# A change to a kernel

A Trainium2 kernel in raw Bass. Each change is traced through the code before it is run; then its result is given, and at the end why.

## The inputs

From the reference program:

~~~python
D_MODEL = 1024
BATCH = 1
SEQ = 256
DEPTH = 1
DEC_BATCH = 8
DEC_SEQ = 1
PAST_LEN = 2048
PAGE_SIZE = 128
A_HEADS = 8
QK_NOPE = 64
QK_ROPE = 32
V_DIM = 64
Q_LORA = 384
KV_LORA = 256
ROPE_BASE = 10000.0
Q_BLOCK = 128
ATTN_SCALE = (QK_NOPE + QK_ROPE) ** -0.5
S_HEADS = 16
S_HEAD_DIM = 64
D_INNER = S_HEADS * S_HEAD_DIM
S_GROUPS = 2
D_STATE = 128
CONV_W = 4
CONV_CH = D_INNER + 2 * S_GROUPS * D_STATE
CHUNK = 128
N_EXPERTS = 64
TOP_K = 6
N_EXP_GROUPS = 8
TOPK_GROUPS = 4
F_EXPERT = 256
F_SHARED = 256
ROUTE_SCALE = 2.5
EPS = 1e-6
IN_SPLITS = (Q_LORA, KV_LORA, QK_ROPE, D_INNER, CONV_CH, S_HEADS, D_MODEL, D_MODEL)
D_IN = Q_LORA + KV_LORA + QK_ROPE + D_INNER + CONV_CH + S_HEADS + 2 * D_MODEL
kernel_name = 'hybrid_mla_ssd_moe_step'
~~~

The reference program's inputs, by name, type and shape:

~~~text
x_prompt: float32 [1, 256, 1024]
x_sample: float32 [8, 1, 1024]
cache_ckv: float32 [1, 160, 128, 256]
cache_kpe: float32 [1, 160, 128, 32]
state_conv: float32 [1, 8, 3, 1536]
state_ssm: float32 [1, 8, 16, 64, 128]
page_table: int32 [8, 16]
c_prompt: float32 [1, 1024]
c_sample: float32 [8, 1024]
w_ada: float32 [1, 1024, 6144]
b_ada: float32 [1, 6144]
g_pre_mix: float32 [1, 1024]
g_post_mix: float32 [1, 1024]
g_pre_ffn: float32 [1, 1024]
g_post_ffn: float32 [1, 1024]
w_in: float32 [1, 1024, 5296]
g_q_a: float32 [1, 384]
w_q_b: float32 [1, 384, 768]
g_kv_a: float32 [1, 256]
w_uk: float32 [1, 256, 8, 64]
w_uv: float32 [1, 256, 8, 64]
w_o_attn: float32 [1, 512, 1024]
conv_w: float32 [1, 4, 1536]
conv_b: float32 [1, 1536]
dt_bias: float32 [1, 16]
a_log: float32 [1, 16]
d_skip: float32 [1, 16]
g_ssd: float32 [1, 1024]
w_o_ssd: float32 [1, 1024, 1024]
w_out: float32 [1, 1024, 1024]
w_router: float32 [1, 1024, 64]
b_router: float32 [1, 64]
w_gate_e: float32 [1, 64, 1024, 256]
w_up_e: float32 [1, 64, 1024, 256]
w_down_e: float32 [1, 64, 256, 1024]
w_gate_s: float32 [1, 1024, 256]
w_up_s: float32 [1, 1024, 256]
w_down_s: float32 [1, 256, 1024]
~~~

## The kernel

This version passes the check below. Parts that the changes do not touch are left out, as marked.

~~~python
from contextlib import ExitStack
import numpy as np
import concourse.bass as bass
from concourse import mybir
F32 = mybir.dt.float32
I32 = mybir.dt.int32
U32 = mybir.dt.uint32
ALU = mybir.AluOpType
ACT = mybir.ActivationFunctionType
AX = mybir.AxisListType
P = 128
D = 1024
KD = D // P
TP, TS = 256, 8
T = TP + TS
ROWS = 1 + TS
NH, NOPE, ROPE, VD = 8, 64, 32, 64
QH = NOPE + ROPE
QL, KVL = 384, 256
SCALE = QH ** -0.5
# ... lines 21 to 35 left out
SH, SP_, NS, SG = 16, 64, 128, 2
DI = SH * SP_
# ... lines 38 to 42 left out
NE, TOPK, NG, TOPG, FE = 64, 6, 8, 4, 256
EPG = NE // NG
ROUTE = 2.5
EPS = 1e-6
BIG = 1e30
NT = 3
TILE_ROWS = (128, 128, 8)
LB = 64
HB = LB // 2
# ... lines 52 to 58 left out
AT_ROWS = HI - 4 * 4 * D
AT_X = AT_ROWS - 4 * 2 * D
# ... lines 61 to 64 left out
EW = GU + 2 * D
# ... lines 66 to 88 left out
for _name, _n in (("ident", P), ("ones", P), ("causal_t", P), ("before", P), ("mask", P), ("cos", T), ("sin", T),
                  ("eps", 1), ("valid", NT), ("later", NBLK - NE),
                  ("count", MAXOVER), ("same_head", NH), ("code", NT), ("parity", 2), ("pair", NE // 2)):
# ... lines 92 to 99 stand in the diff
            return stack.enter_context(nc.semaphore(name))
        def sb(name, shape, dt=F32, stack=top):
            return stack.enter_context(nc.sbuf_tensor(name, shape, dt))
        bank = top.enter_context(nc.psum_tensor("bank", [P, 8, 512], F32))
# ... lines 104 to 115 left out
        row_of = place("row_of", [P, 4, D], AT_ROWS)
        x_rows = place("x_rows", [P, 2, D], AT_X)
# ... lines 118 to 129 left out
        def pcol(name, lo=0, n=None):
# ... lines 131 to 135 left out
        ident, ones, eps = ccol("ident"), ccol("ones"), ccol("eps")
# ... lines 137 to 145 left out
        def link(ins):
            order["dve"] += 1
            ins.then_inc(dve_order, 1)
            nc.vector.wait_ge(dve_order, order["dve"])
        def store(eng, dst, src):
            eng.dma_start(dst, src).then_inc(stored, 16)
# ... lines 152 to 165 left out
        def act_square(n, src, tiles, at=0):
            nc.scalar.activation(sq[:, at:at + tiles, :], src, ACT.Square).then_inc(squares_ready, 1)
        def pe_norm(n, tiles, b, at=0):
# ... lines 169 to 172 left out
        def act_root(n, dim, b):
# ... lines 174 to 176 left out
            nc.scalar.activation(root[:, :], bank[:, b, 0:T], ACT.Sqrt, bias=eps, scale=1.0 / dim).then_inc(root_ready, 1)
# ... lines 178 to 203 left out
        with ExitStack() as mix:
# ... lines 205 to 234 left out
            with ExitStack() as ph:
# ... lines 236 to 307 left out
                with nc.Block() as block:
# ... lines 309 to 439 left out
                    def _(act):
# ... lines 441 to 446 left out
                        act.activation(w2[:, :], w1[:, :], ACT.Exp, scale=-1.0).then_inc(exp_dt, 1)
# ... lines 448 to 454 left out
                        for t, (kind, i) in enumerate(tiles[n_dve:]):
                            act.wait_ge(win_done, n_dve + t + 1)
                            dst = {"z": gate_z, "ga": gate_a, "gb": gate_b}[kind]
# ... lines 458 to 463 left out
            with att_in:
# ... lines 465 to 501 left out
                with ExitStack() as ph:
# ... lines 503 to 515 left out
                    HH = NH // 2
# ... lines 517 to 523 left out
                    with nc.Block() as block:
# ... lines 525 to 538 left out
                        def _(act):
# ... lines 540 to 546 left out
                            def off_part(half):
                                act.wait_ge(s_done, half + 1)
                                act.copy(s[:, half * HH:(half + 1) * HH, P:2 * P], pair_scores(half)[:, :, 0:P]).then_inc(off_ready, 1)
                            def exps(half):
                                act.wait_ge(max_ready1, half + 1)
                                for hd in range(half * HH, (half + 1) * HH):
                                    act.activation(s[:, hd, 0:P], s[:, hd, 0:P], ACT.Exp, bias=mx[:, hd, 0:1], scale=SCALE,
                                                   accum_out=sm[:, hd, 0:1])
                                    ins = act.activation(s[:, hd, P:], s[:, hd, P:], ACT.Exp, bias=mx[:, hd, 1:2], scale=SCALE,
                                                         accum_out=sm[:, hd, 1:2])
# ... lines 557 to 565 left out
                        def _(pe):
# ... lines 567 to 589 left out
                            for half in range(2):
                                pe.wait_ge(k_took, (half + 1) * HH)
# ... lines 592 to 611 left out
                            def turn_probs(half):
                                pe.wait_ge(prob_ready, half + 1)
# ... lines 614 to 642 left out
                        def _(dve):
# ... lines 644 to 652 left out
                            def largest(half):
                                hs = slice(half * HH, (half + 1) * HH)
                                dve.wait_ge(s_done, half + 1)
                                link(dve.tensor_tensor(s[:, hs, 0:P], own_scores(half), mask, ALU.add))
                                dve.tensor_reduce(mx[:, hs, 0], s[:, hs, 0:P], AX.X, ALU.max)
                                dve.wait_ge(off_ready, half + 1)
                                link(dve.tensor_tensor(s[:, hs, 2 * P:], pair_scores(half)[:, :, P:], mask, ALU.add))
                                link(dve.tensor_reduce(mx[:, hs, 1], s[:, hs, P:], AX.X, ALU.max))
                                dve.tensor_scalar(mx[:, hs, :], mx[:, hs, :], -SCALE, None, ALU.mult).then_inc(max_ready1, 1)
                            def normalise(half):
                                hs = slice(half * HH, (half + 1) * HH)
                                dve.wait_ge(exp_done, half + 1)
# ... lines 665 to 689 left out
                with ExitStack() as ph:
# ... lines 691 to 726 left out
                    with nc.Block() as block:
# ... lines 728 to 735 left out
                        def _(pe):
# ... lines 737 to 807 left out
                            pe.transpose(bank[0:TS, 0, P:2 * P], total[:, :], ident).then_inc(stats_done, 1)
                            weigh(TS - 1)
                            pe.wait_ge(new_ready, 1)
                            pe.transpose(bank[:, 2, 0:TS], wfull[:, :, :].rearrange("p g h -> p (g h)"), ident[0:TS, 0:TS]).then_inc(wt_done, 1)
# ... lines 812 to 841 left out
                        def _(act):
                            for b in range(TS):
# ... lines 844 to 847 left out
                                act.activation(prob[b % 2][:, :], bank[:, 4 + b % 2, :], ACT.Exp, bias=neg_max[:, b:b + 1],
                                               scale=SCALE, accum_out=total[:, b:b + 1]).then_inc(exp5, 1)
# ... lines 850 to 855 left out
                        def _(dve):
# ... lines 857 to 899 left out
                            dve.tensor_tensor(wn[:, :, 0:NH], ex5[:, 4:5, :].to_broadcast([TS, TS, NH]),
                                              ident[0:TS, 0:TS].unsqueeze(2).to_broadcast([TS, TS, NH]), ALU.mult).then_inc(new_ready, 1)
# ... lines 902 to 929 left out
            with ExitStack() as ph:
                NC, HG = TP // CH, SH // SG
# ... lines 932 to 970 left out
                with nc.Block() as block:
# ... lines 972 to 987 left out
                    def _(pe):
                        def outers(pair):
                            pe.wait_ge(xs_took, 1)
                            pe.wait_ge(bm_ready, 1)
                            if pair:
                                pe.wait_ge(st_ready, 2 * pair)
# ... lines 994 to 1053 left out
                        pe.transpose(bank[0:4 * KD, 0, P:2 * P], vec[:, :, :].rearrange("p a k -> p (a k)"), ident).then_inc(tm_done, 1)
# ... lines 1055 to 1098 left out
                    def _(act):
# ... lines 1100 to 1118 left out
                        def prompt_squares(g):
                            act.wait_ge(gated, g + 1)
                            act.activation(squares[g], o_ssd[:, 4 * g:4 * g + 4, 0:TP], ACT.Square).then_inc(squares_ready, 1)
# ... lines 1122 to 1142 left out
                    def _(dve):
# ... lines 1144 to 1161 left out
                        def weigh_state(g):
                            hs = slice(g * HG, (g + 1) * HG)
# ... lines 1164 to 1167 left out
                        def weigh_out(g):
                            hs = slice(g * HG, (g + 1) * HG)
# ... lines 1170 to 1175 left out
                        def final_state(g):
                            hs = slice(g * HG, (g + 1) * HG)
# ... lines 1178 to 1181 left out
                            dve.tensor_tensor(hf[:, hs, :], hf[:, hs, :], got[1], ALU.add).then_inc(h_ready6, 1)
# ... lines 1183 to 1260 left out
            with ExitStack() as ph:
# ... lines 1262 to 1266 left out
                with nc.Block() as block:
# ... lines 1268 to 1271 left out
                    def _(sp):
# ... lines 1273 to 1275 left out
                        sp.dma_start(x_rows[:, :, :], io["x_rows"]).then_inc(rows_loaded, 16)
                        sp.wait_ge(vec_stored, 16)
                        sp.dma_start(row_of[:, :, :].rearrange("p a d -> p (a d)"), vec_rows.to_broadcast([P, 4 * D])).then_inc(rows_loaded, 16)
# ... lines 1279 to 1309 left out
                    def _(act):
                        act.activation(out_sq, out_sq, ACT.Square).then_inc(squares_s, 1)
                        act.wait_ge(sums_s, 1)
                        act.activation(roots[:, :, TP:T], bank[:, 6, 0:SG * TS].rearrange("p (g b) -> p g b", g=SG), ACT.Sqrt, bias=eps,
                                       scale=1.0 / (DI // SG)).then_inc(rooted_s, 1)
# ... lines 1315 to 1347 left out
        choice_rows = nc.dram_tensor("choice_rows", [T * TOPK, D], F32, kind="Internal").ap()
        with ExitStack() as moe:
# ... lines 1350 to 1357 left out
            tok_f = sb("tok_f", [P, NE // 2], stack=moe)
            hs = sb("hs", [P, 2, T], stack=moe)
# ... lines 1360 to 1364 left out
            slot_b = sb("slot_b", [P, EW], stack=moe)
            xg = [sb(f"xg{i}", [P, D], stack=moe) for i in range(2)]
# ... lines 1367 to 1396 left out
            with ExitStack() as ph:
# ... lines 1398 to 1408 left out
                notg = sb("notg", [P, NT, NG], stack=ph)
                one_c = sb("one_c", [P, NE], stack=ph)
                key = sb("key", [P, NT, NE], stack=ph)
                listed_f = sb("listed_f", [P, 2 * HB], stack=ph)
                listed_p = sb("listed_p", [P, 2 * HB, 2], stack=ph)
# ... lines 1414 to 1419 left out
                dummy = sb("spare", [P, 1], stack=ph)
# ... lines 1421 to 1427 stand in the diff
                ss_ready, rooted, x1_ready, h2_ready, tr_done, tr_took, srow_done, srow_took = (
# ... lines 1429 to 1434 left out
                with nc.Block() as block:
                    @block.sync
                    def _(sp):
                        sp.dma_start(w_r[:, :, :], io["w_units"][U_SDN, :, 2 * D:2 * D + KD * NE].rearrange("p (k e) -> p k e", k=KD)
                                     ).then_inc(w_r_in, 16)
# ... lines 1440 to 1451 left out
                    @block.gpsimd
# ... lines 1453 to 1458 stand in the diff
                        pool.dma_start(tok_rows[TP:T, :], rows_s[:, :]).then_inc(rows_stored, 16)
                        pool.wait_ge(h2_ready, 2)
# ... lines 1461 to 1466 stand in the diff
                    @block.tensor
                    def _(pe):
# ... lines 1469 to 1513 left out
                        pe.wait_ge(w_r_in, 16)
# ... lines 1515 to 1534 left out
                        pe.transpose(bank[0:NE, 5, 256 + P:256 + P + TS], key[0:TS, 1, :], ident[0:TS, 0:TS]).then_inc(key_done, 1)
# ... lines 1536 to 1539 left out
                        pe.matmul(bank[NE:2 * NE, 4, 0:P], key[:, 2, :], ident, start=True, stop=True).then_inc(key_done, 1)
# ... lines 1541 to 1550 left out
                    def _(act):
                        def square(i, src):
                            act.activation(junk, src, ACT.Square, accum_out=ss[:, i:i + 1]).then_inc(ss_ready, 1)
                            act.wait_ge(ss_ready, i + 1)
                            act.activation(rt[:, i:i + 1], ss[:, i:i + 1], ACT.Sqrt, bias=eps, scale=1.0 / D).then_inc(rooted, 1)
                        def sample_root(n):
                            act.wait_ge(s_summed, n + 1)
                            act.activation(root_s[:, :], sum_s[:, :], ACT.Sqrt, bias=eps, scale=1.0 / D).then_inc(s_rooted, 1)
# ... lines 1559 to 1562 left out
                        act.activation(sqs[:, :, :].rearrange("p k t -> p (k t)"), bank[:, 5, 0:KD * TS], ACT.Square).then_inc(sqs_ready, 1)
# ... lines 1564 to 1569 left out
                        act.activation(sqs[:, :, :], x1_s[:, :, :], ACT.Square).then_inc(sqs_ready, 1)
# ... lines 1571 to 1592 left out
                    def _(dve):
# ... lines 1594 to 1599 left out
                        def residual(j):
# ... lines 1601 to 1604 left out
                            dve.tensor_tensor(x_rows[:, j, :], h2[:, j, :], x_rows[:, j, :], ALU.add).then_inc(x1_ready, 1)
                            dve.wait_ge(x1_ready, j + 1)
                        def modulate(j):
# ... lines 1608 to 1611 left out
                            dve.tensor_tensor(h2[:, j, :], h2[:, j, :], row_of[:, 2, :], ALU.add).then_inc(h2_ready, 1)
# ... lines 1613 to 1616 left out
                        def sample_scale(n, src, gain_s, plus, dst, done):
# ... lines 1618 to 1621 left out
                            dve.tensor_tensor(dst, tmp_s[:, :, :], plus, ALU.add).then_inc(done, 1)
# ... lines 1623 to 1702 left out
            with ExitStack() as ph:
                NPAIR, NYO = NE // 2, 2
# ... lines 1705 to 1710 left out
                yo = [flat_sq[:, i * D:(i + 1) * D] for i in range(NYO)]
                wgt = sb("wgt", [P, NT, NE], stack=ph)
                e2 = sb("e2", [TS, NE], stack=ph)
                need = sb("need", [P, NT], stack=ph)
                cnt = sb("cnt", [1, NE], stack=ph)
                comb = sb("comb", [P, NCOMB], stack=ph)
# ... lines 1717 to 1723 stand in the diff
                wcol = sb("wcol", [P, NT, 1], stack=ph)
                w_sd = sb("w_sd", [P, 2, D], stack=ph)
                blocks = sb("blocks", [1, MAXOVER], I32, stack=ph)
                owners = sb("owners", [1, MAXOVER], I32, stack=ph)
# ... lines 1728 to 1734 stand in the diff
                assert nc.sbuf_base <= AT_SAMP
                pick = halves[0:1, 0:MAXOVER * (NBLK - NE)].rearrange("p (n b) -> p n b", n=MAXOVER)
                spare = slot_b[:, 0:2 * D].bitcast(I32)
                tab2_e, tab2_g = spare[0:LB, 0:NBLK - NE], spare[0:LB, NBLK - NE:2 * (NBLK - NE)]
                tab2_s = spare[0:LB, 2 * (NBLK - NE):3 * (NBLK - NE)]
# ... lines 1740 to 1753 stand in the diff
                ht_done, ht_ready, y_ready = sem("ht_done", ph), sem("ht_ready", ph), sem("y_ready", ph)
                comb_done, wgt_ready, wrow_done, w_ready = (sem("comb_done", ph), sem("wgt_ready", ph), sem("wrow_done", ph),
                                                            sem("w_ready", ph))
                cnt_done, over_ready, w6_ready, spread_done, wc_ready = (sem("cnt_done", ph), sem("over_ready", ph), sem("w6_ready", ph),
                                                                         sem("spread_done", ph), sem("wc_ready", ph))
# ... lines 1759 to 1765 left out
                taken2, dve_order2 = sem("taken2", ph), sem("dve_order2", ph)
# ... lines 1767 to 1772 stand in the diff
                def overflow(eng):
                    eng.wait_ge(over_ready, 1)
                    return eng.value_load(over[0:1, 0:1], min_val=0, max_val=MAXOVER)
                with nc.Block() as block:
                    @block.sync
                    def _(sp):
                        sp.dma_start(comb[:, :], io["comb"]).then_inc(comb_in, 16)
                        for e in range(NE):
# ... lines 1781 to 1786 left out
                            if e == SHARED_AT - 4:
                                sp.dma_start(w_sd[:, :, :], io["w_units"][U_SDN, :, 0:2 * D].rearrange("p (k c) -> p k c", k=2)
                                             ).then_inc(w_sd_in, 16)
                        more = overflow(sp)
                        with sp.If(more > 0):
                            sp.wait_ge(listed, 1)
                            with sp.Fori(0, more) as n:
                                e = sp.value_load(owners[0:1, bass.ds(n, 1)], min_val=0, max_val=NE - 1)
                                sp.dma_start(gu_at[0], io["w_e"][bass.ds(e, 1)].rearrange("a p c -> (a p) c")[:, 0:GU]).then_inc(w_in2, 16)
                                sp.dma_start(dn_at[0], io["w_e"][bass.ds(e, 1)].rearrange("a p c -> (a p) c")[:, GU:EW]).then_inc(w_in2, 16)
# ... lines 1797 to 1803 stand in the diff
                        sp.wait_ge(y_done, 3)
                        store(sp, io["y"][TP:T, :], y_s)
                        sp.wait_ge(stored, n_stored[0])
                    @block.gpsimd
                    def _(pool):
                        def scatter_samples(q):
                            pool.wait_ge(y_ready, 2 * q + 2)
                            pool.indirect_dma_start(choice_rows,
                                                    bass.IndirectOffsetOnAxis(ap=tab_s[:, q:q + 1].bitcast(U32), axis=0),
                                                    yo[q % NYO][0:LB, :], None, bounds_check=T * TOPK - 1,
                                                    oob_is_err=False).then_inc(y_out[q % NYO], 16)
                        for q in range(NPAIR):
                            if q + AHEAD < NPAIR:
                                gather(pool, q + AHEAD)
                            if q >= 2:
                                scatter_samples(q - 2)
# ... lines 1820 to 1828 stand in the diff
                                blk = pool.value_load(blocks[0:1, bass.ds(n, 1)], min_val=0, max_val=NBLK - NE - 1)
                                e = pool.value_load(owners[0:1, bass.ds(n, 1)], min_val=0, max_val=NE - 1)
                                pool.tensor_copy(gi[:, :], tab2_g[:, bass.ds(blk, 1)]).then_inc(idx2, 1)
                                pool.tensor_copy(si[:, :], tab2_s[0:HB, bass.ds(blk, 1)]).then_inc(idx2, 1)
                                pool.tensor_copy(ti[:, :], tok2[:, bass.ds(blk, 1)]).then_inc(idx2, 1)
                                pool.tensor_copy(wcol[:, :, :], wgt[:, :, bass.ds(e, 1)]).then_inc(idx2, 1)
                                pool.wait_ge(idx2, 4 * n + 4)
                                pool.sem_inc(pool_order, 1)
                                pool.indirect_dma_start(xg[0][0:LB, :], None, tok_rows,
# ... lines 1838 to 1850 left out
                    def _(pe):
                        def turn_half(q, h):
                            pe.wait_ge(x_in[q % AHEAD], 16 * (q // AHEAD + 1))
                            if 2 * q + h:
                                pe.wait_ge(xt_ready, 2 * q + h)
                            for i in range(KD // 2):
                                k = KD // 2 * h + i
                                mm = pe.transpose(bank[:, 5, i * P:(i + 1) * P], xg[q % AHEAD][:, k * P:(k + 1) * P], ident)
                            mm.then_inc(xt_done, 1)
                        def down_half(q, h, b):
# ... lines 1861 to 1867 stand in the diff
                                    for l in range(2):
                                        lo = l * LB + e % 2 * HB
                                        mm = pe.matmul(bank[lo:lo + HB, b, :], ht[e % 4][:, k, l * HB:(l + 1) * HB],
                                                       dn_w[e % SLOTS][:, k, h * 512:(h + 1) * 512], start=(k == 0), stop=(k == 1))
                            mm.then_inc(half_done, 1)
                        def combine(n):
# ... lines 1874 to 1876 left out
                            for l in range(2):
                                at = slice(l * LB, (l + 1) * LB)
                                mm = pe.matmul(bank[:, 2 * l + h, :], wmat[q % 2][at, :], yo[q % NYO][at, h * 512:(h + 1) * 512],
                                               start=(q == 0), stop=(q == NPAIR - 1))
                            mm.then_inc(comb_done, 1)
# ... lines 1882 to 1890 left out
                        def counts():
                            for i, tiles in enumerate(((0, 1), (2,))):
# ... lines 1893 to 1896 left out
                        def spread_weights():
                            pe.wait_ge(comb_in, 16)
                            pe.wait_ge(w6_ready, 1)
                            pe.matmul(bank[0:TS * TOPK, 7, 2 * P:2 * P + TOPK], spread, w6[:, :], start=True, stop=True).then_inc(spread_done, 1)
                        def sample_rows(n):
                            for i in range(2):
# ... lines 1903 to 1908 stand in the diff
                            for k in range(2):
                                pe.matmul(bank[:, 2 * j + h, :], hs[:, k, j * P:(j + 1) * P], w_sd[:, k, h * 512:(h + 1) * 512],
# ... lines 1911 to 1913 left out
                        for e in range(NE):
                            pe.wait_ge(gu_in[e % SLOTS], 16 * (e // SLOTS + 1))
                            pe.wait_ge(xt_ready, e // 2 * 2 + 2)
# ... lines 1917 to 1937 left out
                            if e == 10:
                                pe.wait_ge(wc_ready, 1)
# ... lines 1940 to 1943 left out
                            if e == 9:
# ... lines 1945 to 1950 stand in the diff
                            for k in range(2):
# ... lines 1952 to 1956 left out
                        down_half(NPAIR - 1, 0, 6)
                        down_half(NPAIR - 1, 1, 5)
                        combine(NE - 2)
                        combine(NE - 1)
                        with pe.If(more > 0):
# ... lines 1962 to 1971 left out
                            with pe.Fori(0, more) as n:
# ... lines 1973 to 1993 left out
                                for h in range(2):
                                    for k in range(2):
                                        for l in range(2):
                                            mm = pe.matmul(bank[l * LB:l * LB + HB, 6 - h, :], ht[0][:, k, l * HB:(l + 1) * HB],
# ... lines 1998 to 2002 left out
                                for h in range(2):
                                    for l in range(2):
                                        at = slice(l * LB, (l + 1) * LB)
                                        mm = pe.matmul(bank[:, 4 + 2 * l + h, :], wmat[0][at, :], yo[0][at, h * 512:(h + 1) * 512],
                                                       start=True, stop=True)
                                mm.then_inc(comb_done2, 1)
# ... lines 2009 to 2020 stand in the diff
                        def rows_half(n):
# ... lines 2022 to 2025 left out
                            act.copy(xt[q % 2][:, KD // 2 * h:KD // 2 * (h + 1), :], bank[:, 5, :].rearrange("p (k n) -> p k n", n=P)
                                     ).then_inc(xt_ready, 1)
# ... lines 2028 to 2038 left out
                        with act.If(more > 0):
                            act.wait_ge(comb_done, NE)
                            with act.Fori(0, more) as n:
# ... lines 2042 to 2044 left out
                                act.activation(sg[0][:, :], bank[0:LB, 4, 0:FE], ACT.Silu).then_inc(sg_ready2, 1)
# ... lines 2046 to 2061 stand in the diff
                            q, h = n // 2, n % 2
                            dve.wait_ge(half_done, n + 1)
                            if q >= NYO:
                                dve.wait_ge(comb_done, 2 * (q - NYO) + h + 1)
                                dve.wait_ge(y_out[q % NYO], 16 * (q // NYO))
                            dve.tensor_copy(yo[q % NYO][:, h * 512:(h + 1) * 512], bank[:, b, :]).then_inc(y_ready, 1)
                        def weights():
                            valid = ccol("valid")
                            link(dve.tensor_tensor(wgt[:, :, :], chosen[:, :, :], score[:, :, :], ALU.mult))
                            link(dve.tensor_reduce(need[:, :], wgt[:, :, :], AX.X, ALU.add))
# ... lines 2072 to 2085 left out
                        def weight_matrix(q):
# ... lines 2087 to 2089 left out
                            if q >= 2:
                                dve.wait_ge(comb_done, 2 * (q - 2) + 2)
                            dve.scalar_tensor_tensor(wmat[q % 2][:, :], iota, tok_f[:, q:q + 1], bank[:, 7, P:2 * P],
                                                     ALU.is_equal, ALU.mult).then_inc(w_ready, 1)
                        def count_blocks():
# ... lines 2095 to 2098 left out
                            for r in range(1, ROUNDS):
                                ins = dve.tensor_scalar(behind[:, (r - 1) * NE:r * NE], cnt[:, :], float(r * HB), None, ALU.is_gt)
                            link(ins)
                            link(dve.tensor_tensor_scan(behind_n[:, :], one_r[:, :], behind[:, :], 0.0, ALU.mult, ALU.add))
                            dve.tensor_copy(over[:, :], behind_n[:, NBLK - NE - 1:]).then_inc(over_ready, 1)
                        def spread_out():
# ... lines 2105 to 2111 stand in the diff
                                dve.wait_ge(ht_done, e - 1)
                            dve.tensor_tensor(hh[e % 2][:, :], sg[e % 2][:, :], bank[LB:2 * LB, 4, 0:FE], ALU.mult).then_inc(hh_ready, 1)
# ... lines 2114 to 2124 left out
                            if 1 <= e <= TOPK:
                                weight_of(e - 1)
                            elif e == TOPK + 1:
                                count_blocks()
                            elif e == 9:
                                spread_out()
                            elif 12 <= e < 20:
# ... lines 2132 to 2137 stand in the diff
                        half_out(NE - 1, 5)
                        with dve.If(more > 0):
# ... lines 2140 to 2176 left out
                            with dve.Fori(0, more) as n:
# ... lines 2178 to 2181 left out
                                dve.scalar_tensor_tensor(wmat[0][:, :], iota, ti[:, 0:1], bank[:, 7, P:2 * P],
                                                         ALU.is_equal, ALU.mult).then_inc(w_ready2, 1)
                                dve.wait_ge(y_done2, n + 1)
                                for l in range(2):
                                    for h in range(2):
                                        at = slice(l * LB, l * LB + HB)
                                        ins = dve.tensor_copy(yo[0][at, h * 512:(h + 1) * 512], bank[at, 6 - h, :])
                                ins.then_inc(y_ready2, 1)
                                dve.wait_ge(comb_done2, n + 1)
                                dve.tensor_copy(y_more, bank[:, 4:8, :]).then_inc(taken2, 1)
# ... lines 2192 to 2206 stand in the diff
    return w.reshape(k, P, n, c).transpose(2, 1, 0, 3)
# ... lines 2208 to 2210 left out
def lay_out(i):
# ... lines 2212 to 2216 left out
    a["x_rows"] = xs[0:TP].reshape(2, P, D).transpose(1, 0, 2)
# ... lines 2218 to 2220 left out
    at = np.cumsum([0, QL, KVL, ROPE, DI, CC, SH, D, D])
    part = [w[:, at[n]:at[n + 1]] for n in range(8)]
    half = ROPE // 2
# ... lines 2224 to 2255 left out
        lo, hi = PARAMS[name]
# ... lines 2257 to 2263 left out
    lo = PARAMS["heads"][0]
# ... lines 2265 to 2269 left out
def constants():
    con = np.zeros((P, NCON), np.float32)
    def put(name, v):
        lo, hi = CONSTS[name]
# ... lines 2274 to 2280 left out
    half = ROPE // 2
    place = np.concatenate([np.arange(TP), np.full(TS, PAST)]).astype(np.float32)
    inv = (np.float32(10000.0) ** (-np.arange(half, dtype=np.float32) / half)).astype(np.float32)
# ... lines 2284 to 2287 left out
    put("later", np.arange(NBLK - NE)[None, :])
    put("count", np.arange(1, MAXOVER + 1)[None, :])
    put("same_head", r[:, None] % 32 == np.arange(NH)[None, :])
    tok = np.array([0, TP, P])[None, :] + r[:, None]
    put("valid", (np.arange(NT)[None, :] != 1) | (r[:, None] < TS))
    put("code", NOWHERE + 1 - 8 * tok)
    put("parity", r[:, None] % 2 == np.arange(2)[None, :])
    put("pair", r[:, None] % NE // 2 == np.arange(NE // 2)[None, :])
    comb = np.zeros((P, NCOMB), np.float32)
    comb[:, 0:P] = r[None, :] + P * (r[:, None] >= LB)
    pair = np.arange(TS * TOPK)
# ... lines 2299 to 2305 stand in the diff
    from concourse.bass_utils import run_bass_kernel_spmd
# ... lines 2307 to 2325 left out
~~~

## The check

Each version is built for the chip and then run in the instruction-level simulator with its race detector on. The run must end, and the outputs must be finite and agree with the reference within bounds. A version can fail by a data race, a semaphore race, a deadlock, NaN or inf, wrong values, a read of memory that it has not written, or a refusal by the build. The simulator fills memory that was never written with NaN and refuses most reads of bytes that still belong to an earlier tile.

## Change 1, to the kernel above

~~~diff
--- before.py
+++ after.py
@@ -92,8 +92,11 @@
     CONSTS[_name] = (_at, _at + _n)
     _at += _n
 NCON = _at
-NCOMB = P + TS * TOPK + TOPK + TS
+NCOMB = P + TS * TOPK + TOPK + TS + TS
 SHARED_AT = 24
+SHARED_S_AT = 40
+LAST_AT = 50
+SUMMED = LB + TS
 def build(nc, io):
     with ExitStack() as top:
         def sem(name, stack=top):
@@ -1421,7 +1424,7 @@
                 junk, part_s = flat_sq[:, 0:D], flat_sq[:, D:2 * D]
                 h2t = x
                 assert nc.sbuf_base <= AT_SAMP
-                w_r_in, cleared = sem("w_r_in", ph), sem("cleared", ph)
+                w_r_in, cleared, rows_cleared = sem("w_r_in", ph), sem("cleared", ph), sem("rows_cleared", ph)
                 sp_done, part_took, t_done, ssum_done, sqs_ready, ones_done, s_summed, s_rooted, x1s_ready, h2s_ready = (
                     sem("sp_done", ph), sem("part_took9", ph), sem("t_done", ph), sem("ssum_done", ph), sem("sqs_ready", ph),
                     sem("ones_done", ph), sem("s_summed", ph), sem("s_rooted", ph), sem("x1s_ready", ph), sem("h2s_ready", ph))
@@ -1453,6 +1456,8 @@
                     def _(pool):
                         for i in range(2):
                             pool.memset(xg[i][:, :], 0.0).then_inc(cleared, 1)
+                        pool.wait_ge(cleared, 1)
+                        pool.dma_start(choice_rows[TP * TOPK:T * TOPK, :], xg[0][0:TS * TOPK, :]).then_inc(rows_cleared, 16)
                         pool.wait_ge(h2_ready, 1)
                         pool.dma_start(tok_rows[0:P, :], h2[:, 0, :]).then_inc(rows_stored, 16)
                         pool.wait_ge(srow_took, 1)
@@ -1461,6 +1466,7 @@
                         pool.dma_start(tok_rows[P:TP, :], h2[:, 1, :]).then_inc(rows_stored, 16)
                         pool.wait_ge(cleared, 2)
                         pool.wait_ge(rows_stored, 48)
+                        pool.wait_ge(rows_cleared, 16)
                         pool.wait_ge(tab_ready, 1)
                         for e in range(2):
                             gather(pool, e)
@@ -1717,7 +1723,8 @@
                 w6 = sb("w6", [TS, TOPK], stack=ph)
                 picked_s = sb("picked_s", [TS * TOPK, TOPK], stack=ph)
                 wv_s = sb("wv_s", [TS * TOPK, 1], stack=ph)
-                wc_s = sb("wc_s", [TS * TOPK, TS], stack=ph)
+                wc_s = sb("wc_s", [SUMMED, TS], stack=ph)
+                w_last = sb("w_last", [LB, TS], stack=ph)
                 gi = sb("gi", [LB, 1], I32, stack=ph)
                 si = sb("si", [HB, 1], I32, stack=ph)
                 ti = sb("ti", [P, 1], stack=ph)
@@ -1728,7 +1735,8 @@
                 found = sb("found", [1, MAXOVER], stack=ph)
                 found_e = sb("found_e", [1, MAXOVER], stack=ph)
                 spare2 = sb("spare2", [P, 1], stack=ph)
-                sums = sb("sums", [P, NT], stack=ph)
+                sums = sb("sums", [P, 5], stack=ph)
+                rest_of = sb("rest_of", [P, 2], stack=ph)
                 inv = sb("inv", [P, NT], stack=ph)
                 on_s = slice(LB, LB + TS)
                 rows_t = flat_x[on_s, 0:2 * D].rearrange("p (j d) -> p j d", j=2)
@@ -1740,14 +1748,15 @@
                 tok2_i, tok2_j = spare[:, 3 * (NBLK - NE):4 * (NBLK - NE)], spare[:, 4 * (NBLK - NE):5 * (NBLK - NE)]
                 tok2 = slot_b[:, 5 * (NBLK - NE):6 * (NBLK - NE)]
                 more_f = slot_b[:, 6 * (NBLK - NE):6 * (NBLK - NE) + (ROUNDS - 1) * HB].rearrange("p (r b) -> p r b", b=HB)
-                cr_s = slot_b[0:TS * TOPK, 2 * D:3 * D]
+                cr_s = w_sd[0:SUMMED, 0, :]
                 y_s = slot_b[on_s, 2 * D:3 * D]
                 y = slot_b[:, 3 * D:5 * D].rearrange("p (j d) -> p j d", j=2)
                 y_more = slot_b[:, 3 * D:5 * D].rearrange("p (b c) -> p b c", b=4)
                 junk = slot_b[:, 5 * D:6 * D]
                 iota, spread = comb[:, 0:P], comb[0:TS, P:P + TS * TOPK]
                 rank_of, place_of = (comb[0:TS * TOPK, P + TS * TOPK:P + TS * TOPK + TOPK],
-                                     comb[0:TS * TOPK, P + TS * TOPK + TOPK:])
+                                     comb[0:TS * TOPK, P + TS * TOPK + TOPK:P + TS * TOPK + TOPK + TS])
+                samples = comb[0:LB, P + TS * TOPK + TOPK + TS:]
                 comb_in, w_sd_in = sem("comb_in", ph), sem("w_sd_in", ph)
                 y_out = [sem(f"y_out{i}", ph) for i in range(NYO)]
                 xt_ready, sg_ready, hh_ready = sem("xt_ready", ph), sem("sg_ready", ph), sem("hh_ready", ph)
@@ -1767,6 +1776,8 @@
                 listed, list_order, more_ready, more_done = (sem("listed", ph), sem("list_order", ph), sem("more_ready", ph),
                                                              sem("more_done", ph))
                 scattered, rows_in = sem("scattered", ph), sem("rows_in", ph)
+                shs_done, shs_took, last_done, last_ready = sem("shs_done", ph), sem("shs_took", ph), sem("last_done", ph), sem("last_ready", ph)
+                half_scaled, rest_ready = sem("half_scaled", ph), sem("rest_ready", ph)
                 sum_done, inv_in, inv_rooted, y_done = (sem("sum_done", ph), sem("inv_in", ph),
                                                         sem("inv_rooted", ph), sem("y_done", ph))
                 rowt_done, rowt_took, act_order = sem("rowt_done", ph), sem("rowt_took", ph), sem("act_order", ph)
@@ -1797,7 +1808,8 @@
                                 sp.wait_ge(y_done2, n + 1)
                                 sp.sem_inc(sp_order, 1)
                         sp.wait_ge(scattered, 1)
-                        sp.dma_start(cr_s, choice_rows[TP * TOPK:T * TOPK, :]).then_inc(rows_in, 16)
+                        sp.wait_ge(shs_took, 4)
+                        sp.dma_start(cr_s[0:TS * TOPK, :], choice_rows[TP * TOPK:T * TOPK, :]).then_inc(rows_in, 16)
                         for j in range(2):
                             sp.wait_ge(y_done, j + 1)
                             store(sp, io["y"][j * P:(j + 1) * P, :], y[:, j, :])
@@ -1820,9 +1832,8 @@
                             if q == NPAIR // 2:
                                 more = overflow(pool)
                         scatter_samples(NPAIR - 2)
-                        scatter_samples(NPAIR - 1)
-                        for half in range(NYO):
-                            pool.wait_ge(y_out[half], 16 * NPAIR // NYO)
+                        pool.wait_ge(y_out[0], 16 * (NPAIR // 2))
+                        pool.wait_ge(y_out[1], 16 * (NPAIR // 2 - 1))
                         with pool.If(more > 0):
                             pool.wait_ge(listed, 1)
                             with pool.Fori(0, more) as n:
@@ -1861,7 +1872,9 @@
                             pe.wait_ge(ht_ready, 2 * q + 2)
                             for e in (2 * q, 2 * q + 1):
                                 pe.wait_ge(dn_in[e % SLOTS], 16 * (e // SLOTS + 1))
-                            if 2 * q + h:
+                            if b == 5:
+                                pe.wait_ge(xt_ready, NE)
+                            elif 2 * q + h:
                                 pe.wait_ge(y_ready, 2 * q + h)
                             for k in range(2):
                                 for e in (2 * q, 2 * q + 1):
@@ -1903,6 +1916,19 @@
                                 k = 2 * (n % 4) + i
                                 mm = pe.transpose(bank[0:TS, 7, (2 + i) * P:(3 + i) * P], (samp[:, 2, k, :], x1_s[:, k, :])[n // 4], ident)
                             mm.then_inc(rowt_done, 1)
+                        def shared_rows(n):
+                            if n == 0:
+                                pe.wait_ge(w_sd_in, 16)
+                            for k in range(2):
+                                mm = pe.matmul(bank[on_s, 7, 256:512], hs[:, k, TP:T], w_sd[:, k, n * 256:(n + 1) * 256],
+                                               start=(k == 0), stop=(k == 1))
+                            mm.then_inc(shs_done, 1)
+                        def last_weights():
+                            for e in (NE - 2, NE - 1):
+                                lo = e % 2 * HB
+                                mm = pe.matmul(bank[lo:lo + HB, 7, 256:256 + TS], wgt[0:TS, 1, e:e + 1].to_broadcast([TS, HB]), ident[0:TS, 0:TS],
+                                               start=True, stop=True)
+                            mm.then_inc(last_done, 1)
                         def shared_down(n):
                             j, h = n // 2, n % 2
                             pe.wait_ge(w_sd_in, 16)
@@ -1945,6 +1971,12 @@
                                 spread_weights()
                             if 12 <= e < 20:
                                 sample_rows(e - 12)
+                            if SHARED_S_AT < e <= SHARED_S_AT + 4:
+                                pe.wait_ge(shs_took, e - SHARED_S_AT)
+                            if SHARED_S_AT <= e < SHARED_S_AT + 4:
+                                shared_rows(e - SHARED_S_AT)
+                            if e == LAST_AT:
+                                last_weights()
                             if e % 2:
                                 weight_rows(e // 2)
                             pe.wait_ge(hh_ready, e + 1)
@@ -2009,12 +2041,14 @@
                                 pe.wait_ge(added2, n + 1)
                                 pe.sem_inc(pe_order, 1)
                         pe.wait_ge(ht_ready, NE)
-                        for i, b in enumerate((4, 7)):
-                            for k in range(2):
-                                pe.matmul(bank[on_s, b, :], hs[:, k, TP:T], w_sd[:, k, i * 512:(i + 1) * 512], start=(k == 0), stop=False)
+                        pe.wait_ge(wc_ready, 1)
+                        pe.wait_ge(last_ready, 1)
                         pe.wait_ge(rows_in, 16)
                         for i, b in enumerate((4, 7)):
-                            mm = pe.matmul(bank[on_s, b, :], wc_s[:, :], cr_s[:, i * 512:(i + 1) * 512], start=False, stop=True)
+                            pe.matmul(bank[on_s, b, :], wc_s[:, :], cr_s[:, i * 512:(i + 1) * 512], start=True, stop=False)
+                        for i, b in enumerate((4, 7)):
+                            mm = pe.matmul(bank[on_s, b, :], w_last[:, :], yo[(NPAIR - 1) % NYO][0:LB, i * 512:(i + 1) * 512],
+                                           start=False, stop=True)
                         mm.then_inc(sum_done, 1)
                     @block.scalar
                     def _(act):
@@ -2046,16 +2080,21 @@
                                 act.wait_ge(added2, n + 1)
                                 act.sem_inc(act_order, 1)
                         act.activation(spare2[:, :], eps, ACT.Sqrt)
-                        act.wait_ge(comb_done, NE)
-                        def tail_root(n, at, acc):
-                            act.activation(junk[at, :].rearrange("p (a b) -> p a b", a=2), acc, ACT.Square,
-                                           accum_out=sums[at, n:n + 1]).then_inc(inv_in, 1)
-                            act.wait_ge(inv_in, n + 1)
-                            act.activation(inv[at, n:n + 1], sums[at, n:n + 1], ACT.Sqrt, bias=eps[at, :], scale=1.0 / D).then_inc(inv_rooted, 1)
-                        for j in range(2):
-                            tail_root(j, slice(0, P), bank[:, 2 * j:2 * j + 2, :])
+                        def square(n, at, acc, out):
+                            act.activation(out, acc, ACT.Square, accum_out=sums[at, n:n + 1]).then_inc(inv_in, 1)
+                        for h in range(2):
+                            act.wait_ge(comb_done, NE - 1 + h)
+                            for j in range(2):
+                                square(2 * h + j, slice(0, P), bank[:, 2 * j + h, :], junk[:, 0:512])
+                                if h:
+                                    act.wait_ge(rest_ready, 1)
+                                    act.wait_ge(inv_in, 3 + j)
+                                    act.activation(inv[:, j:j + 1], sums[:, 2 + j:3 + j], ACT.Sqrt, bias=rest_of[:, j:j + 1], scale=1.0 / D
+                                                   ).then_inc(inv_rooted, 1)
                         act.wait_ge(sum_done, 1)
-                        tail_root(2, on_s, bank[on_s, 4:8:3, :])
+                        square(4, on_s, bank[on_s, 4:8:3, :], junk[on_s, :].rearrange("p (a b) -> p a b", a=2))
+                        act.wait_ge(inv_in, 5)
+                        act.activation(inv[on_s, 2:3], sums[on_s, 4:5], ACT.Sqrt, bias=eps[on_s, :], scale=1.0 / D).then_inc(inv_rooted, 1)
                     @block.vector
                     def _(dve):
                         def half_out(n, b):
@@ -2105,7 +2144,9 @@
                             dve.wait_ge(spread_done, 1)
                             link(dve.tensor_tensor(picked_s[:, :], bank[0:TS * TOPK, 7, 2 * P:2 * P + TOPK], rank_of, ALU.mult))
                             link(dve.tensor_reduce(wv_s[:, :], picked_s[:, :], AX.X, ALU.add))
-                            dve.tensor_scalar(wc_s[:, :], place_of, wv_s[:, 0:1], None, ALU.mult).then_inc(wc_ready, 1)
+                            link(dve.memset(wc_s[:, :], 0.0))
+                            dve.tensor_copy(wc_s[on_s, :], ident[on_s, LB:LB + TS])
+                            dve.tensor_scalar(wc_s[0:TS * TOPK, :], place_of, wv_s[:, 0:1], None, ALU.mult).then_inc(wc_ready, 1)
                         for e in range(NE):
                             dve.wait_ge(sg_ready, e + 1)
                             if e >= 2:
@@ -2132,6 +2173,14 @@
                                 n = e - 12
                                 dve.wait_ge(rowt_done, n + 1)
                                 dve.tensor_copy(rows_t[:, n // 4, n % 4 * 256:(n % 4 + 1) * 256], bank[0:TS, 7, 256:512]).then_inc(rowt_took, 1)
+                            elif SHARED_S_AT <= e < SHARED_S_AT + 4:
+                                n = e - SHARED_S_AT
+                                dve.wait_ge(shs_done, n + 1)
+                                dve.tensor_copy(w_sd[on_s, 0, n * 256:(n + 1) * 256], bank[on_s, 7, 256:512]).then_inc(shs_took, 1)
+                            elif e == LAST_AT:
+                                dve.wait_ge(last_done, 1)
+                                dve.scalar_tensor_tensor(w_last[:, :], samples, tok_f[0:LB, NPAIR - 1:NPAIR], bank[0:LB, 7, 256:256 + TS],
+                                                         ALU.is_equal, ALU.mult).then_inc(last_ready, 1)
                             if e == NE // 2:
                                 more = overflow(dve)
                         half_out(NE - 2, 6)
@@ -2192,15 +2241,26 @@
                                 dve.wait_ge(taken2, n + 1)
                                 dve.sem_inc(dve_order2, 1)
                                 dve.tensor_tensor(bank[:, 0:4, :], bank[:, 0:4, :], y_more, ALU.add).then_inc(added2, 1)
-                        def tail_row(n, at, acc, gain_row, plus, dst):
+                        gains = row_of[:, 3, :]
+                        for h in range(2):
+                            cols = slice(h * 512, (h + 1) * 512)
+                            dve.wait_ge(comb_done, NE - 1 + h)
+                            if h == 0:
+                                dve.wait_ge(inv_in, 2)
+                                dve.tensor_scalar(rest_of[:, :], sums[:, 0:2], 1.0 / D, EPS, ALU.mult, ALU.add).then_inc(rest_ready, 1)
+                            for j in range(2):
+                                dve.tensor_tensor(y[:, j, cols], bank[:, 2 * j + h, :], gains[:, cols], ALU.mult).then_inc(half_scaled, 1)
+                        def tail_row(n, at, plus, dst):
                             dve.wait_ge(inv_rooted, n + 1)
                             link(dve.reciprocal(inv[at, n:n + 1], inv[at, n:n + 1]))
-                            link(dve.scalar_tensor_tensor(dst.rearrange("p (a b) -> p a b", a=2), acc, inv[at, n:n + 1],
-                                                          gain_row.rearrange("p (a b) -> p a b", a=2), ALU.mult, ALU.mult))
-                            dve.tensor_tensor(dst, dst, plus, ALU.add).then_inc(y_done, 1)
+                            dve.scalar_tensor_tensor(dst, dst, inv[at, n:n + 1], plus, ALU.mult, ALU.add).then_inc(y_done, 1)
+                        dve.wait_ge(half_scaled, 4)
                         for j in range(2):
-                            tail_row(j, slice(0, P), bank[:, 2 * j:2 * j + 2, :], row_of[:, 3, :], x_rows[:, j, :], y[:, j, :])
-                        tail_row(2, on_s, bank[on_s, 4:8:3, :], rows_t[:, 0, :], rows_t[:, 1, :], y_s)
+                            tail_row(j, slice(0, P), x_rows[:, j, :], y[:, j, :])
+                        dve.wait_ge(sum_done, 1)
+                        link(dve.tensor_tensor(y_s.rearrange("p (a b) -> p a b", a=2), bank[on_s, 4:8:3, :],
+                                               rows_t[:, 0, :].rearrange("p (a b) -> p a b", a=2), ALU.mult))
+                        tail_row(2, on_s, rows_t[:, 1, :], y_s)
 OUTPUTS = {"y": [T, D], "ckv": [P, 2, T], "kpe": [ROPE, T], "conv_p": [P, KC, CW - 1], "conv_s": [P, KC, CW - 1, TS],
            "ssm_p": [P, SH, SP_], "ssm_s": [P, TS, SH, SP_]}
 def tiles_of(w, n, k=KD, c=P):
@@ -2299,7 +2359,8 @@
     at = P + TS * TOPK
     comb[0:TS, P:at] = np.arange(TS)[:, None] == pair[None, :] // TOPK
     comb[0:TS * TOPK, at:at + TOPK] = pair[:, None] % TOPK == np.arange(TOPK)[None, :]
-    comb[0:TS * TOPK, at + TOPK:] = pair[:, None] // TOPK == np.arange(TS)[None, :]
+    comb[0:TS * TOPK, at + TOPK:at + TOPK + TS] = pair[:, None] // TOPK == np.arange(TS)[None, :]
+    comb[:, at + TOPK + TS:] = TP + np.arange(TS)[None, :]
     return {"consts": con, "comb": comb, "rope_row": np.broadcast_to((r[:, None] % ROPE).astype(np.float32), (P, TS * NPG // 4))}
 def kernel(**inputs):
     import concourse.bacc as bacc
~~~

### Trace

1. Diff in order.
- Constants: NCOMB grows by 8, SHARED_S_AT 40, LAST_AT 50, SUMMED 72.
- Router phase: `rows_cleared`; a Pool DMA zeroes `choice_rows[1584 - 48 + 0 : ...]`, the 48 sample rows, from `xg[0]`.
- Tiles: `wc_s` [72,8], `w_last` [64,8], `sums` [P,5], `rest_of`. `cr_s` moves into `w_sd` plane 0, and `samples` is new in `comb`.
- SP waits `shs_took` 4. Pool drops the last scatter.
- `down_half` on bank 5 waits `xt_ready`.
- PE `shared_rows`, `last_weights`, and a new tail into banks 4 and 7.
- ACT squares by halves; DVE scales by halves.
- Host `comb` gets token numbers 256..263.

2. Are the cleared rows ordered? The start is TP*TOPK = 1536 and the end T*TOPK = 1584, so 48 rows. Both memsets precede `pool.wait_ge(cleared, 1)`; the increments come from one engine, and the first belongs to `xg[0]`. The gathers, which overwrite `xg[0]`, follow `rows_cleared` 16 on Pool, and so do all scatters. Closed.

3. Pool counts. Scatters now cover q = 0..30: 16 even ones give `y_out[0]` = 256, 15 odd ones give 240. The waits are 16*16 and 16*15. DVE at q = 31 waits `y_out[1]` for 16*15 = 240, which is reached. Pool no longer waits `y_ready` 64 before the overflow loop. What could it overwrite early? `xg[0]` was last transposed for pair 30, before `y_ready` 62. The loop also waits `listed`. No gap shows.

4. Are the last pair's sample results kept? Their rows in `choice_rows` stay zero, or are filled by the overflow scatter. `w_last` puts `wgt[s, e]` on partitions 0..31 for expert 62 and 32..63 for 63, matching `lo = l * LB + e % 2 * HB` with l = 0. `samples` holds 256+s against `tok_f[:, 31]`; the ordinary iota on those partitions is 0..127, and `code` gives tile 1 the tokens TP+r. The matmul uses `yo[1][0:64]`, which overflow leaves alone because it uses `yo[0]`. Nothing is counted twice.

5. `down_half(31, 1, 5)`: bank 5 was last filled by the 64th half transpose and read by the ACT copy that brings `xt_ready` to 64. `y_ready` 63 protected bank 6, not this one. `down_half(31, 0, 6)` keeps `y_ready` 62.

6. `w_sd` reuse. `shared_rows(0)` at e = 40 reads columns 0:256; DVE then overwrites partitions 64..71, plane 0, columns 0:256. `shared_rows(1)` at 41 waits `shs_took` 1 and reads 256:512, untouched so far. The last is n = 3 at e = 43; at 44 PE waits 4. The prompt's `shared_down` calls start at SHARED_AT = 24 and come earlier on PE, where matmuls complete in order; their exact call lines are left out. SP waits `shs_took` 4 before writing partitions 0..47. Partitions 48..63 hold finite weights against zeros of `wc_s`; 64..71 meet the identity. `memset` of `wc_s` is linked before both writers, and the unlinked copy precedes the incrementing instruction on a FIFO engine. No unwritten byte enters the K = 72 matmul.

7. Bank 7 at e = 41: `shared_rows(1)` then `weight_rows(20)`, while DVE may read 256:512. Different columns, same bank. `sample_rows` and `weight_rows` have this shape at e = 13; the waits inside `weight_rows` are left out, so an ordering cannot be confirmed or denied. The bytes do not overlap. After `last_weights` at 50 the first bank 7 write at 51 is in columns 128:256, again disjoint. This stays a small risk.

8. Can the handshakes lock? DVE at e = 40 waits `shs_done` 1 after its `hh_ready`; PE issues `shared_rows(0)` before waiting `hh_ready` 41. PE's wait for `shs_took` 1 comes at 41. Likewise `last_done` at 50. No cycle.

9. Final sample sum. PE waits `ht_ready` 64, so DVE has left bank 4; `w_ready` for pair 31 and `last_ready` clear bank 7. Each bank starts with start=True on partitions 64..71, then adds with start=False; the banks differ, so no start clears the other's bits. K = 72 and K = 64 operands both begin at partition 0, and the output starts at 64, a legal column tile.

10. Tail, ACT. `comb_done` 63 means combine(62), banks 0 and 2; 64 means banks 1 and 3. The indices `2 * j + h` agree. Sums 0,1 are h = 0 and 2,3 are h = 1; `inv_in` 3+j protects each root and `rest_ready` its bias. The root takes sums[2+j]/D + (sums[j]/D + EPS), the right mean. `junk[:, 0:512]` is rewritten by squares 0, 1, 2 without a wait; nobody reads it, and ACT is strict FIFO.

11. Tail, DVE. `y` in `slot_b` is written already at `comb_done` 63: have the expert weights there been used? Both last `down_half` calls precede combine(62) on PE, so yes. `half_scaled` 4 closes the in-place read of `y`, and `link` closes `inv` and `y_s`.

12. Do ACT and DVE read one bank together? For banks 0 and 2, DVE waits `inv_in` 2. For banks 1 and 3 it waits only `comb_done` 64, as ACT does; banks 4 and 7 similarly. These are read against read, so no data depends on order, yet the Trainium skill's PSUM page makes even two reads on one bank and quadrant a collision. By timing, DVE starts h = 0 only after two ACT squares, then spends two 512-element PSUM passes while ACT squares banks 1 and 3; ACT's work is likely over first. The sample read comes after two 1024-wide rows. Overlap is possible, not certain.

13. `comb` slices: 48 rows with 6, then with 8 columns, then 64 rows with 8; host and kernel agree. Space growth is under 100 bytes per partition.

14. Forecast: values, counts and handshakes hold. The riskiest new access is DVE's read of banks 1 and 3 beside ACT's, not closed by a semaphore but read-only and apart by timing. A pass is the likelier result, a PSUM bank conflict the main alternative.

Verdict before the run: it passes the check (chance of passing: 68 in 100).

### Result

The version failed with a data race.

~~~text
PsumBankConflict: PSUM bank conflict (core 0): PE WRITE(bank) and the earlier DVE READ(bank) both use PSUM bank 7, partitions 0-31, and nothing orders them: the earlier instruction is DVE instruction #776 and engine PE is only synchronized with DVE instructions through #775.
Prior Instruction I-10281 : DVE TensorScalarPtr wait:S[last_done]>=1 out=[dt.float32@w_last_set:[[8, 64], [1, 8]]] in=[dt.float32@comb_set+190:[[198, 64], [1, 8]], dt.float32@tok_f_set+31:[[32, 64], [1, 1]], dt.float32@bank_set+3840:[[4096, 64], [1, 8]]] op0=AluOpType.is_equal reverse0=False op1=AluOpType.mult reverse1=False apply_transpose=False is_tensor_scalar_addr=False is_scalar_tensor_tensor=True is_tensor_tensor_scan=False negate_second_output=False  update:S[last_ready]++1
Current Instruction I-8490 :  PE Matmult wait:S[w_ready]>=25 out=[dt.float32@bank_set+3712:[[4096, 32], [1, 128]]] in=[dt.float32@con_set:[[1521, 128], [1, 128]], dt.float32@wgt_set+50:[[192, 128], [0, 32]]] start_tensor_calc=True stop_tensor_calc=True tile_size=(128, 32) tile_position=(0, 0) 
~~~

## Trying a fix

Step 7 named this pair as a small risk. #776 is `w_last`'s read of bank 7, announced by `last_ready`; `weight_rows(25)` at e = 51 waits for `w_ready` 25, not for `last_ready`. `last_ready` is needed before that write. Step 12's unordered reads of banks 1, 3, 4 and 7 share the slip.

~~~diff
--- before.py
+++ after.py
@@ -1974,4 +1974,6 @@
                             if SHARED_S_AT < e <= SHARED_S_AT + 4:
                                 pe.wait_ge(shs_took, e - SHARED_S_AT)
+                            if e == LAST_AT + 1:
+                                pe.wait_ge(last_ready, 1)
                             if SHARED_S_AT <= e < SHARED_S_AT + 4:
                                 shared_rows(e - SHARED_S_AT)
@@ -2250,4 +2252,6 @@
                                 dve.tensor_scalar(rest_of[:, :], sums[:, 0:2], 1.0 / D, EPS, ALU.mult, ALU.add).then_inc(rest_ready, 1)
                             for j in range(2):
+                                if h:
+                                    dve.wait_ge(inv_in, 3 + j)
                                 dve.tensor_tensor(y[:, j, cols], bank[:, 2 * j + h, :], gains[:, cols], ALU.mult).then_inc(half_scaled, 1)
                         def tail_row(n, at, plus, dst):
@@ -2259,4 +2263,5 @@
                             tail_row(j, slice(0, P), x_rows[:, j, :], y[:, j, :])
                         dve.wait_ge(sum_done, 1)
+                        dve.wait_ge(inv_in, 5)
                         link(dve.tensor_tensor(y_s.rearrange("p (a b) -> p a b", a=2), bank[on_s, 4:8:3, :],
                                                rows_t[:, 0, :].rearrange("p (a b) -> p a b", a=2), ALU.mult))
~~~

PE now reaches the bank 7 write at e = 51 only after the `w_last` read, which DVE issues in its iteration 50 and which needs only `last_done`, so no cycle appears. The tail waits count ACT's squares 3, 4 and 5; ACT needs only `rest_ready` from DVE, given earlier. No space or count changes. The remaining risk is another unordered access that the first report hid. Chance of passing: 80 in 100.

The patched version failed with a data race.

~~~text
RaceCondition: Single-core race (core 0)
WRITE(slot_b) without proper synchronization with prior op WRITE(slot_b) which is Activation instruction #415, but this WRITE is only synchronized with Activation instructions through #413.
Prior Instruction I-9608 : ACT Activation wait:S[comb_done]>=63 out=[dt.float32@slot_b_set+5120:[[6144, 128], [1, 512]], dt.float32@sums_set:[[5, 128], [1, 1]]] in=[dt.float32@bank_set:[[4096, 128], [1, 512]], 0, 1, 0] func=ActivationFunctionType.Square  update:S[inv_in]++1
Current Instruction I-9609 : ACT Activation out=[dt.float32@slot_b_set+5120:[[6144, 128], [1, 512]], dt.float32@sums_set+1:[[5, 128], [1, 1]]] in=[dt.float32@bank_set+1024:[[4096, 128], [1, 512]], 0, 1, 0] func=ActivationFunctionType.Square  update:S[inv_in]++1
~~~

### A second try, on top of the first

The first fault is gone: no bank 7 conflict is reported, and another fault that it hid shows. Both instructions of the new message are ACT squares: #415 is `square(0, ...)`, waiting `comb_done` 63, and the current one is `square(1, ...)`. Both write their elementwise result to `junk[:, 0:512]`, at 5120 in `slot_b`, while ACT is synchronized only through #413. The change's `square` raises `inv_in` and goes on; the former `tail_root` waited for `inv_in` after each square. Squares 1 and 2 thus overwrite `junk` unordered, while 3 follows the wait for 3 and 4 the wait for 4. Step 10 took strict FIFO as enough, but write after write needs the semaphore too. Each square must wait for all earlier ones; doing so inside `square` covers every call.

~~~diff
--- before.py
+++ after.py
@@ -2084,4 +2084,6 @@
                         act.activation(spare2[:, :], eps, ACT.Sqrt)
                         def square(n, at, acc, out):
+                            if n:
+                                act.wait_ge(inv_in, n)
                             act.activation(out, acc, ACT.Square, accum_out=sums[at, n:n + 1]).then_inc(inv_in, 1)
                         for h in range(2):
~~~

Square n starts after the n earlier increments of `inv_in`, all from ACT's own squares, so no cycle is possible and every write to `junk` is ordered. DVE's waits for 2, 3, 4 and 5 keep their counts, and each later increment now follows the counted ones. Space is unchanged. The risk is a further hidden race in the tail, among `inv`, `y` or the final sample sum; recounting those waits shows none. Chance of passing: 82 in 100.

The patched version passed the check.

The run confirms that the patched version passes; it was not run on a chip. The patch cures both reported faults, since `last_ready` 1 now precedes `weight_rows(25)` and each square waits for the earlier ones. The DVE waits for `inv_in` 3, 4 and 5 were not tested alone; they keep ACT's and DVE's reads of one bank apart in banks 1, 3, 4 and 7, and leave reads of different banks free to overlap. That `weight_rows(25)` waits for `w_ready` 25 and not for `last_ready` rests on the message, which prints the first wait and says that PE is synchronized only through #775; the lines of `weight_rows` are left out. Nothing in the printed tail reads `junk`, so the wait inside `square` guards no value that the tail uses: it gives the check the order that it demands between the writes.

## Why change 1 failed

By the Trainium skill's PSUM page, two engines need an order per bank and quadrant, so disjoint columns do not help. Before the change no `w_last` read existed, and `tail_root` held each square. The second rule: two writes of the same bytes by one engine other than PE, whose matmuls complete in order, need the first one's completion, which FIFO issue does not show. On a chip an overlap in one bank and quadrant raises `PSUM_COLLISION`, and colliding reads mostly return wrong data; how often these two would overlap was not measured.

The trace in hindsight. Step 7 tested bytes instead of bank and quadrant, though step 12 later cited the right rule. The printed contrast was `if SHARED_S_AT < e <= SHARED_S_AT + 4:` with its `shs_took` wait. That wait stands in the iteration after each `shared_rows` call, and `LAST_AT` had no such wait. It does not stand between `shared_rows(1)` and `weight_rows(20)` at e = 41, and what orders DVE's read there is not printed; the passing run reported no conflict there. Step 8 tested e = 50 only for a deadlock. Step 14 then said that the handshakes hold and placed the main risk of a bank conflict in banks 1 and 3, not in bank 7 at e = 51.

Step 12 named ACT and DVE reading one bank unordered, and excused it "by timing"; timing orders nothing. The patched version orders these reads with `inv_in` 3, 4 and 5. Neither run reported them, and whether the check would have done so is not shown, because the waits were added before a run reached a verdict on the tail.

Step 10 let strict FIFO settle the repeated writes of `junk`. The run of the first try refused exactly that, and the wait inside `square` mended it.

To carry over. When a change adds an access to a PSUM bank, find the accesses by other engines to that bank and quadrant before and after it, whatever their columns, reads against reads included, and the wait that orders each pair. A wait on a result that DVE issued before its read does not cover that read. When a change takes a wait out from between two instructions of one engine, check the scratch that both write, even if nobody reads it.
